# A change to a kernel

A Trainium2 kernel in Tile for eight cores. Each change is traced through the code before it is run; then its result is given, and at the end why.

## The inputs

From the reference program:

~~~python
D_MODEL = 1024
BATCH = 1
SEQ = 1024
DEPTH = 1
GRID_W = 64
CTX_LEN = 256
MIX_WIDTH = D_MODEL
POOL_WIDTH = MIX_WIDTH // 2
N_POOL_GROUPS = 4
POOL_GROUP_DIM = POOL_WIDTH // N_POOL_GROUPS
POOL_WINDOWS = (2, 4, 8, 16)
ATTN_WIDTH = MIX_WIDTH - POOL_WIDTH
N_HEADS = 8
HEAD_DIM = ATTN_WIDTH // N_HEADS
NA_KH = 8
NA_KW = 16
NA_QB = 16
NA_KB = 32
NA_NCB = GRID_W // NA_QB
D_FF = 4 * D_MODEL
N_MOD = 6
EPS = 1e-6
kernel_name = 'hybrid_pool_natten_dit_block'
_drawn_inputs = setup_float32
def setup_float32(seed: int = 0) -> dict:
    key = jax.random.key(0)
    ks = jax.random.split(key, 17)
    D = D_MODEL
    nrm = jax.random.normal
    return {
        'x': nrm(ks[0], (BATCH, SEQ, D), jnp.float32),
        'c': nrm(ks[1], (BATCH, D), jnp.float32),
        'ctx': nrm(ks[2], (BATCH, CTX_LEN, D), jnp.float32),
        'c_ctx': nrm(ks[3], (D,), jnp.float32),
        'w_mod': nrm(ks[4], (DEPTH, D, N_MOD * D), jnp.float32) * (0.5 * D ** -0.5),
        'b_mod': nrm(ks[5], (DEPTH, N_MOD * D), jnp.float32) * 0.02,
        'g_pre_mix': 1.0 + 0.1 * nrm(ks[6], (DEPTH, D), jnp.float32),
        'g_post_mix': 1.0 + 0.1 * nrm(ks[7], (DEPTH, D), jnp.float32),
        'g_pre_mlp': 1.0 + 0.1 * nrm(ks[8], (DEPTH, D), jnp.float32),
        'g_post_mlp': 1.0 + 0.1 * nrm(ks[9], (DEPTH, D), jnp.float32),
        'w_in': nrm(ks[10], (DEPTH, D, POOL_WIDTH + 3 * ATTN_WIDTH), jnp.float32) * D ** -0.5,
        'pool_w': nrm(ks[11], (DEPTH, N_POOL_GROUPS, POOL_GROUP_DIM, POOL_GROUP_DIM), jnp.float32) * POOL_GROUP_DIM ** -0.5,
        'pool_scale': 1.0 + 0.1 * nrm(ks[12], (DEPTH, POOL_WIDTH), jnp.float32),
        'rpb': 0.1 * nrm(ks[13], (DEPTH, N_HEADS, 2 * NA_KH - 1, 2 * NA_KW - 1), jnp.float32),
        'w_out': nrm(ks[14], (DEPTH, MIX_WIDTH, D), jnp.float32) * MIX_WIDTH ** -0.5,
        'w_mlp_in': nrm(ks[15], (DEPTH, D, D_FF), jnp.float32) * D ** -0.5,
        'w_mlp_out': nrm(ks[16], (DEPTH, D_FF, D), jnp.float32) * D_FF ** -0.5,
    }
def setup_float32(seed=0):
    import zlib
    import numpy as np
    out = dict(_drawn_inputs(seed))
    spreads = {}
    factors = {'rpb': 8.0}
    for name, (base, spread) in spreads.items():
        noise = np.random.default_rng([zlib.crc32(name.encode()), seed]).standard_normal(out[name].shape)
        drawn = base * np.exp(spread * noise) if base else spread * noise
        out[name] = __import__('jax').numpy.asarray(drawn.astype(out[name].dtype))
    for name, factor in factors.items():
        out[name] = (out[name] * factor).astype(out[name].dtype)
    return out
def setup_inputs():
    return {k: jnp.asarray(v).astype(jnp.bfloat16) for k, v in setup_float32(0).items()}
~~~

## The kernel

This version passes the check below.

~~~python
from concourse import mybir, bass
from concourse.replica_groups import get_cc_xor_peer_info
import numpy as np
import ml_dtypes
from contextlib import ExitStack
BF = mybir.dt.bfloat16
F32 = mybir.dt.float32
AF = mybir.ActivationFunctionType
OP = mybir.AluOpType
AX = mybir.AxisListType
BFNP = ml_dtypes.bfloat16
G8 = [list(range(8))]
NEG = -1.0e30
DBG = False
def input_shard_spec():
    return {
        "w_mlp_in": (None, None, "hbm"),
        "w_mlp_out": (None, "hbm", None),
        "rpb": (None, ("core_a", "core_b", "hbm"), None, None),
        "ctx": (None, ("core_a", "core_b", "hbm"), None),
    }
def _mask_tables():
    tok = np.arange(1024)
    row, col = tok // 64, tok % 64
    qh = np.zeros((64, 1024), np.float32)
    km = np.zeros((64, 1024), np.float32)
    for r in range(16):
        qh[r] = row == r
        rs = min(max(r - 4, 0), 8)
        km[r] = np.where((row >= rs) & (row < rs + 8), 0.0, NEG)
    grp = [0, 1, 2, 0]
    for n in range(4):
        kc0 = min(max(16 * n - 8, 0), 32)
        for qc in range(16):
            i = 16 + grp[n] * 16 + qc
            qg = 16 * n + qc
            qs = min(max(qg - 8, 0), 48)
            qh[i] += (col == qg)
            inblk = (col >= kc0) & (col < kc0 + 32)
            ok = (col >= qs) & (col < qs + 16)
            km[i] = np.where(inblk, np.where(ok, 0.0, NEG), km[i])
    qh = qh.reshape(64, 2, 8, 4, 16).transpose(0, 1, 3, 4, 2).reshape(64, 1024)
    return np.stack([qh, km]).astype(BFNP)
def _pool_tables():
    out = np.zeros((4, 128, 400), np.float32)
    for g, w in enumerate((2, 4, 8, 16)):
        lo = w // 2
        hi = w - 1 - lo
        B = np.zeros((1024, 1024), np.float32)
        for t in range(1024):
            s, e = max(t - lo, 0), min(t + hi + 1, 1024)
            B[s:e, t] = 1.0 / (e - s)
            B[t, t] -= 1.0
        out[g, :, 0:128] = B[0:128, 0:128]
        out[g, :, 128:256] = B[128:256, 128:256]
        out[g, :, 256:384] = B[896:1024, 896:1024]
        out[g, :, 384:392] = B[0:128, 128:136]
        out[g, :, 392:400] = B[256:384, 248:256]
    return out.astype(BFNP)
def kernel(tc, ins, outs):
    nc = tc.nc
    out = outs[0]
    V, S, P, T, SY = nc.vector, nc.scalar, nc.gpsimd, nc.tensor, nc.sync
    x, win, wmod = ins["x"], ins["w_in"], ins["w_mod"]
    pid = nc.partition_id()
    mask_d = nc.inline_tensor(_mask_tables(), name="mask_d")
    pool_d = nc.inline_tensor(_pool_tables(), name="pool_d")
    id_d = nc.inline_tensor(np.eye(128).astype(BFNP), name="id_d")
    def dbg(name, ap, dt=BF):
        if DBG:
            shp = [int(s) for s in ap.shape]
            d = nc.dram_tensor("dbg_" + name, shp, dt)
            SY.dma_start(out=d.ap() if hasattr(d, "ap") else d[tuple(slice(None) for _ in shp)], in_=ap)
    with tc.sbuf_pool(name="sb", bufs=1) as sb, tc.sbuf_pool(name="wk", bufs=3) as wk, ExitStack() as late_ps:
        ps1 = ExitStack()
        order = ExitStack()
        order.enter_context(tc.manual_schedule(engines={mybir.EngineType.PE, mybir.EngineType.DVE, mybir.EngineType.Activation}))
        pbig = ps1.enter_context(tc.psum_pool(name="pbig", bufs=2))
        psm = ps1.enter_context(tc.psum_pool(name="psm", bufs=4))
        def big(name):
            return pbig.tile([128, 2, 512], F32, name=name, tag="big")
        def sm(shape, dt, name):
            return psm.tile(shape, dt, name=name, tag="sm")
        def gated(i, g):
            if g is not None:
                tc.add_manual_dep(i.ins, g.ins.name, mybir.DependencyInfo(mybir.DependencyClass.Sync, mybir.DependencyReason.DATA), reason="order of the loads")
        ident = sb.tile([128, 128], BF, name="ident")
        crow = sb.tile([16, 128], BF, name="crow")
        xown = sb.tile([128, 1024], BF, name="xown")
        S.dma_start(out=crow[0:8, :], in_=ins["c"].rearrange("o (a p) -> (o a) p", p=128))
        SY.dma_start(out=xown[:], in_=x[0].rearrange("(q r t) d -> r q t d", q=4, r=8, t=32)[bass.ds(pid, 1)])
        S.dma_start(out=crow[8:16, :], in_=ins["c_ctx"].rearrange("(a p) -> a p", p=128))
        S.dma_start(out=ident[:], in_=id_d[:, :])
        wm1 = sb.tile([128, 8, 256], BF, name="wm1")
        SY.dma_start(out=wm1[:], in_=wmod[0, :, bass.ds(pid * 256, 256)].rearrange("(k p) n -> p k n", p=128))
        cown = sb.tile([32, 1024], BF, name="cown")
        SY.dma_start(out=cown[:], in_=ins["ctx"][0])
        vrow = sb.tile([84, 128], BF, name="vrow")
        SY.dma_start(out=vrow[0:48, :], in_=ins["b_mod"].rearrange("o (a p) -> (o a) p", p=128))
        SY.dma_start(out=vrow[48:56, :], in_=ins["g_pre_mix"].rearrange("o (a p) -> (o a) p", p=128))
        Esb = sb.tile([23, 64], BF, name="Esb")
        V.memset(Esb[:], 0.0)
        SY.dma_start(out=Esb[4:19, 16:47], in_=ins["rpb"][0, 0])
        wi = sb.tile([128, 8, 256], BF, name="wi")
        for i, base in enumerate((512, 0, 1024, 1536)):
            SY.dma_start(out=wi[:, :, 64 * i:64 * i + 64],
                         in_=win[0, :, bass.ds(pid * 64 + base, 64)].rearrange("(k p) n -> p k n", p=128))
        Ed = nc.dram_tensor("Ed", [23, 64], BF)
        Td = nc.dram_tensor("Td", [48, 736], BF)
        SY.dma_start(out=Ed[:, :], in_=Esb[:])
        for i, nm in enumerate(("g_post_mix", "g_pre_mlp", "g_post_mlp")):
            SY.dma_start(out=vrow[56 + 8 * i:64 + 8 * i, :], in_=ins[nm].rearrange("o (a p) -> (o a) p", p=128))
        SY.dma_start(out=vrow[80:84, :], in_=ins["pool_scale"].rearrange("o (a p) -> (o a) p", p=128))
        nhalf = sb.tile([128, 1], F32, name="nhalf")
        P.memset(nhalf[:], -0.5)
        epsb = sb.tile([128, 1], F32, name="epsb")
        P.memset(epsb[:], 1e-6)
        warm = sb.tile([128, 1], F32, name="warm")
        S.activation(warm[:], epsb[:], AF.Exp)
        kTc = sb.tile([128, 256], BF, name="kTc")
        P.memset(kTc[64:128, :], 0.0)
        def rstd_of(ss, n, name):
            b_ = sb.tile([n, 2], F32, name=name + "_b")
            V.tensor_scalar(b_[:, 0:1], ss[:, 0:1], 1.0 / 1024, 1e-6, OP.mult, OP.add)
            V.scalar_tensor_tensor(b_[:, 1:2], ss[:, 1:2], 1.0 / 1024, b_[:, 0:1], OP.mult, OP.add)
            rs = sb.tile([n, 1], F32, name=name + "_rs")
            P.tensor_tensor(rs[:], b_[:, 1:2], nhalf[0:n, :], OP.pow)
            return rs
        def sumsq(src, n, name):
            ss = sb.tile([n, 2], F32, name=name + "_ss")
            jk = sb.tile([128, 2, 512], BF, name=name + "_jk", tag="jk")
            S.activation(jk[0:n, 0, :], src[:, 0:512], AF.Square, accum_out=ss[:, 0:1])
            V.scalar_tensor_tensor(jk[0:n, 1, :], src[:, 512:1024], 1.0, src[:, 512:1024], OP.mult, OP.mult, accum_out=ss[:, 1:2])
            return ss
        hot = sb.tile([128, 512], BF, name="hot", tag="yr")
        V.memset(hot[:], 1.0)
        phot = big("phot")
        def heat(n):
            for _ in range(n):
                T.matmul(phot[:, 0, :], lhsT=hot[:, 0:128], rhs=hot[:], start=True, stop=True)
        heat(5)
        pt = sm([128, 16], BF, "p_sil")
        T.transpose(pt[:], crow[:], ident[0:16, 0:16])
        heat(5)
        cf = sb.tile([128, 16], F32, name="cf")
        V.tensor_copy(cf[:], pt[:])
        cneg = sb.tile([128, 16], F32, name="cneg")
        V.tensor_scalar(cneg[:], cf[:], -1.0, 80.0, OP.mult, OP.min)
        cex = sb.tile([128, 16], F32, name="cex")
        S.activation(cex[:], cneg[:], AF.Exp)
        xss = sumsq(xown, 128, "nx")
        rx = rstd_of(xss, 128, "nx")
        V.tensor_scalar(cex[:], cex[:], 1.0, None, OP.add)
        V.reciprocal(cex[:], cex[:])
        sT = sb.tile([128, 2, 8], BF, name="sT")
        V.tensor_tensor(sT[:].rearrange("p a b -> p (a b)"), cex[:], cf[:], OP.mult)
        m1 = sb.tile([128, 4], F32, name="m1")
        m1all = sb.tile([128, 8, 4], F32, name="m1all")
        pm1 = sm([128, 2, 2], F32, "p_m1")
        for j in range(2):
            for k in range(8):
                T.matmul(pm1[:, j, :], lhsT=wm1[:, k, 128 * j:128 * j + 128], rhs=sT[:, :, k], start=(k == 0), stop=(k == 7))
        S.activation(m1[:], pm1[:].rearrange("p a b -> p (a b)"), AF.Copy)
        xn = sb.tile([128, 1024], BF, name="xn", tag="xa")
        V.tensor_scalar(xn[:], xown[:], rx[:, 0:1], None, OP.mult)
        xs = sb.tile([128, 4, 8, 32], BF, name="xs")
        for hf in range(2):
            p = sm([128, 8, 64], BF, "p_x")
            for k in range(8):
                T.transpose(p[:, k, :], xn[64 * hf:64 * hf + 64, 128 * k:128 * k + 128], ident[64 * hf:64 * hf + 64, 64 * hf:64 * hf + 64])
            for s_ in range(2):
                if hf == 0:
                    V.tensor_copy(xs[:, s_, :, :], p[:, :, 32 * s_:32 * s_ + 32])
                else:
                    gx = S.activation(xs[:, 2 + s_, :, :], p[:, :, 32 * s_:32 * s_ + 32], AF.Copy)
        vec = sb.tile([128, 84], F32, name="vec")
        pv = sm([128, 56], BF, "p_v")
        T.transpose(pv[:], vrow[0:56, :], ident[0:56, 0:56])
        V.tensor_copy(vec[:, 0:56], pv[:])
        heat(12)
        css = sumsq(cown, 32, "nc")
        rc = rstd_of(css, 32, "nc")
        xT = sb.tile([128, 4, 8, 8, 32], BF, name="xT", tag="xg")
        cT = sb.tile([128, 8, 8, 32], BF, name="cT")
        cs = sb.tile([128, 8, 32], BF, name="cs")
        qT = sb.tile([128, 1024], BF, name="qT")
        kT = sb.tile([128, 1024], BF, name="kT")
        for t, o in enumerate((15, 7, -1)):
            SY.dma_start(
                out=bass.AP(Td[:, :].tensor, t * 16 * 736, [[32, 23], [736, 16], [1, 32]]),
                in_=bass.AP(Ed[:, :].tensor, 16 + o, [[64, 23], [-1, 16], [1, 32]]))
        gated(SY.dma_start(out=qT[64:128, :], in_=mask_d[0, :, :]), gx)
        gated(SY.dma_start(out=kT[64:128, :], in_=mask_d[1, :, :]), gx)
        bias = sb.tile([128, 2, 3, 384], BF, name="bias")
        for a in range(2):
            for t in range(3):
                SY.dma_start(out=bias[:, a, t, :],
                             in_=bass.AP(Td[:, :].tensor, t * 16 * 736 + (11, 7)[a] * 32,
                                         [[736, 16], [-32, 8], [1, 384]]))
        ptab = sb.tile([128, 400], BF, name="ptab")
        with tc.collective(replica_groups=G8, shared_outs=[m1all[:], xT[:, 0], xT[:, 1], xT[:, 2], xT[:, 3], cT[:]], sems=6) as cc:
            cc.remote_dma_broadcast_einops(m1all[:], m1[:], remote_sem=cc.sems[0], repeat="R p f -> S p R f")
            for q in range(4):
                cc.remote_dma_broadcast_einops(xT[:, q].rearrange("p r k t -> p r (k t)"), xs[:, q].rearrange("p k t -> p (k t)"),
                                               remote_sem=cc.sems[1 + q], repeat="R p f -> S p R f")
            cc.wait_inc(cc.sems[0], 16, acquire=[m1all[:]])
            mm = sb.tile([128, 16, 2], F32, name="mm")
            V.tensor_tensor(mm[:], m1all[:].rearrange("p r (j v) -> p (r j) v", v=2),
                            vec[:, 0:16].rearrange("p (a o) -> p a o", o=1).to_broadcast([128, 16, 2]), OP.add)
            av = sb.tile([128, 8, 2], F32, name="av")
            V.scalar_tensor_tensor(av[:], mm[:, 8:16, :], 1.0,
                                   vec[:, 48:56].rearrange("p (a o) -> p a o", o=1).to_broadcast([128, 8, 2]), OP.add, OP.mult)
            wa = sb.tile([128, 8, 256], BF, name="wa")
            wc = sb.tile([128, 8, 128], BF, name="wc")
            for k in range(8):
                if k % 3 == 2:
                    S.activation(wa[:, k, :], wi[:, k, :], AF.Copy, scale=av[:, k, 0:1])
                else:
                    V.tensor_scalar(wa[:, k, :], wi[:, k, :], av[:, k, 0:1], None, OP.mult)
                if k == 0:
                    shb = sb.tile([128, 8, 2], BF, name="shb")
                    V.tensor_copy(shb[:], mm[:, 0:8, :])
            cn = sb.tile([32, 1024], BF, name="cn")
            V.tensor_scalar(cn[:], cown[:], rc[:, 0:1], None, OP.mult)
            def shifts():
                psh = sm([128, 3], F32, "p_sh")
                for c_, lo, n in ((0, 0, 1), (1, 128, 2)):
                    for k in range(8):
                        T.matmul(psh[:, c_:c_ + n], lhsT=wi[:, k, lo:lo + 128], rhs=shb[:, k, 0:n], start=(k == 0), stop=(k == 7))
                V.tensor_copy(shf[:], psh[:])
            shf = sb.tile([128, 3], F32, name="shf")
            for k in range(8):
                if k % 2:
                    S.activation(wc[:, k, :], wi[:, k, 128:256], AF.Copy, scale=av[:, k, 1:2])
                else:
                    P.tensor_scalar(wc[:, k, :], wi[:, k, 128:256], av[:, k, 1:2], None, OP.mult)
            for q in range(4):
                cc.wait_inc(cc.sems[1 + q], 16, acquire=[xT[:, q]])
            uT = sb.tile([128, 1024], BF, name="uT")
            vn = sb.tile([128, 4, 16, 32], BF, name="vn")
            VU = sb.tile([128, 4, 6, 64], BF, name="VU")
            Vc = sb.tile([128, 2, 64], BF, name="Vc")
            vTc = sb.tile([128, 256], BF, name="vTc")
            pps = {}
            def projB(q, evac=True):
                pB = pps[q] = sm([128, 256], F32, "projB")
                for k in range(8):
                    T.matmul(pB[:], lhsT=wa[:, k, 128:256], rhs=xT[:, q, :, k, :], start=(k == 0), stop=(k == 7))
                if evac:
                    projBe(q)
            def projBe(q):
                pB = pps[q]
                S.activation(kT[0:64, 256 * q:256 * q + 256], pB[0:64, :], AF.Identity, bias=shf[0:64, 1:2])
                pv_ = pB[64:128, :]
                S.activation(vn[64:128, 0::3, 4 * q:4 * q + 4, :], pv_.rearrange("p (r n c) -> p n r c", n=2, c=32), AF.Identity, bias=shf[64:128, 1:2])
                for n in (1, 2):
                    S.activation(vn[64:128, n, 4 * q:4 * q + 4, :], pv_.rearrange("p (r c) -> p r c", c=64)[:, :, 16 * n - 8:16 * n + 24],
                                 AF.Identity, bias=shf[64:128, 1:2])
            def projA(q, evac=True):
                pA = pps["A", q] = sm([128, 256], F32, "projA")
                for k in range(8):
                    T.matmul(pA[:], lhsT=wa[:, k, 0:128], rhs=xT[:, q, :, k, :], start=(k == 0), stop=(k == 7))
                if evac:
                    projAe(q)
            def projAe(q):
                pA = pps["A", q]
                V.tensor_scalar(qT[0:64, :].rearrange("p (a c r) -> p a r c", a=2, r=8)[:, q // 2, 4 * (q % 2):4 * (q % 2) + 4, :],
                                pA[0:64, :].rearrange("p (r c) -> p r c", c=64), shf[0:64, 0:1], 0.125, OP.add, OP.mult)
                V.tensor_scalar(uT[64:128, 256 * q:256 * q + 256], pA[64:128, :], shf[64:128, 0:1], None, OP.add)
            def transV(q):
                p = sm([128, 4, 64], BF, "p_v")
                for n in range(4):
                    T.transpose(p[:, n, :], vn[64:128, n, 4 * q:4 * q + 4, :].rearrange("p a b -> p (a b)"), ident[64:128, 64:128])
                V.tensor_copy(VU[:, q, 0:4], p[:])
            def transU(q):
                p = sm([128, 2, 64], BF, "p_u")
                for b in range(2):
                    T.transpose(p[:, b, :], uT[64:128, 256 * q + 128 * b:256 * q + 128 * b + 128], ident[64:128, 64:128])
                V.tensor_copy(VU[:, q, 4:6], p[:])
            projB(0, False)
            shifts()
            projBe(0)
            projA(0)
            p = sm([128, 8, 32], BF, "p_cx")
            for k in range(8):
                T.transpose(p[:, k, :], cn[:, 128 * k:128 * k + 128], ident[0:32, 0:32])
            V.tensor_copy(cs[:], p[:])
            cc.remote_dma_broadcast_einops(cT[:].rearrange("p r k t -> p r (k t)"), cs[:].rearrange("p k t -> p (k t)"),
                                           remote_sem=cc.sems[5], repeat="R p f -> S p R f")
            cc.wait_inc(cc.sems[5], 16, acquire=[cT[:]])
            projB(1)
            projA(1)
            transV(0)
            transU(0)
            projB(2)
            transV(1)
            transU(1)
        gated(SY.dma_start(out=ptab[:], in_=pool_d[bass.ds(pid // 2, 1), :, :].rearrange("a p n -> p (a n)")), gx)
        wm2 = sb.tile([128, 8, 512], BF, name="wm2", tag="wa8")
        for k in range(4):
            gated(SY.dma_start(out=wm2[:, 2 * k:2 * k + 2, :],
                               in_=wmod[0, 256 * k:256 * k + 256, bass.ds(pid * 512 + 2048, 512)].rearrange("(k p) n -> p k n", p=128)), gx)
        pw = sb.tile([64, 8, 128], BF, name="pw")
        gated(SY.dma_start(out=pw[:], in_=ins["pool_w"][0].rearrange("g (h c) d -> c (g h) d", h=2)), gx)
        wo = sb.tile([128, 8, 1024], BF, name="wo")
        def loadwo(k, g):
            gated(SY.dma_start(out=wo[:, 2 * k:2 * k + 2, :], in_=ins["w_out"][0, 256 * k:256 * k + 256, :].rearrange("(k p) n -> p k n", p=128)), g)
        for k in range(3):
            loadwo(k, gx)
        xres = sb.tile([128, 1024], BF, name="xres")
        xv = x[0].rearrange("(a r n q) d -> a n q r d", a=2, r=8, n=4, q=16)
        pc = sm([128, 256], F32, "p_c")
        for k in range(8):
            T.matmul(pc[:], lhsT=wc[:, k, :], rhs=cT[:, :, k, :], start=(k == 0), stop=(k == 7))
        S.activation(kTc[0:64, :], pc[0:64, :], AF.Identity, bias=shf[0:64, 2:3])
        S.activation(vTc[64:128, :], pc[64:128, :], AF.Identity, bias=shf[64:128, 2:3])
        transV(2)
        def ctxV():
            p = sm([128, 2, 64], BF, "p_vc")
            T.transpose(p[:, 0, :], vTc[64:128, 64:192], ident[64:128, 64:128])
            T.transpose(p[0:64, 1, :], vTc[64:128, 0:64], ident[64:128, 64:128])
            T.transpose(p[64:128, 1, :], vTc[64:128, 192:256], ident[64:128, 64:128])
            V.tensor_copy(Vc[:], p[:])
        send = sb.tile([64, 8, 128], BF, name="send")
        dsend = sb.tile([64, 8, 128], BF, name="dsend")
        def pool_d_(a):
            p = sm([64, 512], F32, "p_d")
            ub = lambda b: VU[:, b // 2, 4 + b % 2, :]
            for bl in range(4):
                b = 4 * a + bl
                t0 = 0 if b == 0 else (256 if b == 7 else 128)
                T.matmul(p[:, 128 * bl:128 * bl + 128], lhsT=ub(b), rhs=ptab[:, t0:t0 + 128], start=True, stop=False)
                if b > 0:
                    T.matmul(p[:, 128 * bl:128 * bl + 8], lhsT=ub(b - 1), rhs=ptab[:, 384:392], start=False, stop=(b == 7))
                if b < 7:
                    T.matmul(p[:, 128 * bl + 120:128 * bl + 128], lhsT=ub(b + 1), rhs=ptab[:, 392:400], start=False, stop=True)
            return V.tensor_copy(dsend[:, 4 * a:4 * a + 4, :].rearrange("p n (q r) -> p n q r", r=8),
                                 p[:].rearrange("p (r n q) -> p n q r", r=8, n=4))
        drecv = sb.tile([64, 8, 128], BF, name="drecv")
        recv = sb.tile([64, 8, 128], BF, name="recv")
        m2 = sb.tile([128, 4], F32, name="m2")
        m2all = sb.tile([128, 8, 4], F32, name="m2all")
        mv = sb.tile([128, 32], F32, name="mv")
        gg = sb.tile([128, 3, 8], BF, name="gg")
        GG = sb.tile([128, 3, 1024], BF, name="GG")
        Gd = nc.dram_tensor("Gd", [24, 128], BF)
        def mod2():
            pv2 = sm([128, 84], BF, "p_v2")
            T.transpose(pv2[:], vrow[:], ident[0:84, 0:84])
            V.tensor_copy(vec[:, 56:84], pv2[:, 56:84])
            pm2 = sm([128, 4], F32, "p_m2")
            for j in range(4):
                for k in range(8):
                    T.matmul(pm2[:, j:j + 1], lhsT=wm2[:, k, 128 * j:128 * j + 128], rhs=sT[:, 0, k:k + 1], start=(k == 0), stop=(k == 7))
            V.tensor_copy(m2[:], pm2[:])
        def exchange():
            with tc.collective(replica_groups=G8, shared_outs=[m2all[:], drecv[:]], sems=2) as cc:
                cc.remote_dma_broadcast_einops(m2all[:], m2[:], remote_sem=cc.sems[0], repeat="R p f -> S p R f")
                cc.remote_dma_broadcast_einops(drecv[:], dsend[:], remote_sem=cc.sems[1], rearrange="R p S f -> S p R f")
                cc.wait_inc(cc.sems[0], 16, acquire=[m2all[:]])
                cc.wait_inc(cc.sems[1], 16, acquire=[drecv[:]])
        PG = []
        def loadG(i, g=None):
            gated(SY.dma_start(out=GG[:, i, :], in_=bass.AP(Gd[:, :].tensor, 1024 * i, [[0, 128], [1, 1024]])), g)
        def gains():
            V.tensor_tensor(mv[:], m2all[:].rearrange("p r j -> p (r j)"), vec[:, 16:48], OP.add)
            V.tensor_tensor(gg[:, 0, :], mv[:, 0:8], vec[:, 56:64], OP.mult)
            V.scalar_tensor_tensor(gg[:, 1, :], mv[:, 16:24], 1.0, vec[:, 64:72], OP.add, OP.mult)
            V.tensor_tensor(gg[:, 2, :], mv[:, 24:32], vec[:, 72:80], OP.mult)
        def gainsT():
            PG.append(sm([24, 128], BF, "p_gg"))
            T.transpose(PG[0][:], gg[:].rearrange("p a b -> p (a b)"), ident[:])
        def gainsD():
            grow = sb.tile([24, 128], BF, name="grow")
            V.tensor_copy(grow[:], PG[0][:])
            SY.dma_start(out=Gd[:, :], in_=grow[:])
            for i in range(2):
                loadG(i)
        gat = xT[:].rearrange("p q r k t -> p (q r k t)").rearrange("p (j h f) -> p j h f", j=8, h=2)
        W1 = sb.tile([128, 8, 8, 256], BF, name="W1")
        W2 = sb.tile([128, 16, 1024], BF, name="W2")
        def loadW1(c_, g):
            gated(SY.dma_start(out=W1[:, c_], in_=ins["w_mlp_in"][0, :, 256 * c_:256 * c_ + 256].rearrange("(k p) n -> p k n", p=128)), g)
        def loadW2(k, g):
            gated(SY.dma_start(out=W2[:, 2 * k:2 * k + 2, :],
                               in_=ins["w_mlp_out"][0, 256 * k:256 * k + 256, :].rearrange("(k p) n -> p k n", p=128)), g)
        qv = qT[:].rearrange("p (a n t) -> p a n t", a=2, n=4)
        kv = kT[:].rearrange("p (r c) -> p r c", c=64)
        KC0 = (0, 8, 24, 32)
        MX = {}
        SC, PR, SU, RI, PTP, PO, OB, PT = {}, {}, {}, {}, {}, {}, {}, {}
        def qk(j):
            a, n = j // 4, j % 4
            t = (0, 1, 1, 2)[n]
            k0 = 4 * a
            lq = qv[:, a, n]
            sc = SC[j] = big("sc")
            kk = lambda r0, r1: kv[:, k0 + r0:k0 + r1, KC0[n]:KC0[n] + 32]
            T.matmul(sc[:, 0, 0:256], lhsT=lq, rhs=kk(0, 8), start=True, stop=False)
            T.matmul(sc[:, 0, 0:256], lhsT=ident[:], rhs=bias[:, a, t, 0:256], start=False, stop=True)
            T.matmul(sc[:, 0, 256:320], lhsT=lq, rhs=kTc[:, 0:64], start=True, stop=True)
            T.matmul(sc[:, 1, 0:128], lhsT=lq, rhs=kk(8, 12), start=True, stop=False)
            T.matmul(sc[:, 1, 0:128], lhsT=ident[:], rhs=bias[:, a, t, 256:384], start=False, stop=True)
            T.matmul(sc[:, 1, 128:320], lhsT=lq, rhs=kTc[:, 64:256], start=True, stop=True)
            if j >= 2:
                for i in range(2 if j >= 4 else 1):
                    T.matmul(sc[:, i, 320:512], lhsT=ident[:], rhs=qT[:, 0:192], start=True, stop=True)
        def maxm(j):
            mx = MX[j] = wk.tile([128, 1], F32, name="mx", tag="mx")
            V.tensor_reduce(mx[:], SC[j][:, :, 0:320], AX.XY, OP.max, negate=True)
        def soft(j):
            mx = MX[j]
            pr = PR[j] = wk.tile([128, 2, 320], BF, name="pr", tag="pr")
            su = SU[j] = wk.tile([128, 1], F32, name="su", tag="su")
            return S.activation(pr[:], SC[j][:, :, 0:320], AF.Exp, bias=mx[:, 0:1], accum_out=su[:, 0:1])
        def ptr(j):
            pr = PR[j]
            ptp = PTP[j] = sm([128, 5, 128], BF, "ptp")
            T.transpose(ptp[:, 0, :], pr[:, 0, 0:128], ident[:])
            T.transpose(ptp[:, 1, :], pr[:, 0, 128:256], ident[:])
            T.transpose(ptp[:, 2, :], pr[:, 1, 0:128], ident[:])
            T.transpose(ptp[:, 3, :], pr[:, 1, 128:256], ident[:])
            T.transpose(ptp[0:64, 4, :], pr[:, 0, 256:320], ident[:])
            T.transpose(ptp[64:128, 4, :], pr[:, 1, 256:320], ident[:])
        def pvm(j):
            a, n = j // 4, j % 4
            pT = PT[j]
            po = PO[j] = sm([128, 64], F32, "p_o")
            vch = [VU[:, a, n, :], VU[:, a + 1, n, :], VU[:, a + 2, n, :], Vc[:, 0, :], Vc[:, 1, :]]
            for i in range(5):
                T.matmul(po[:], lhsT=pT[:, i, :], rhs=vch[i], start=(i == 0), stop=(i == 4))
        def ptc(j):
            pT = PT[j] = wk.tile([128, 5, 128], BF, name="pT", tag="pT")
            V.tensor_copy(pT[:], PTP[j][:])
        def obm(j):
            ob = OB[j] = wk.tile([128, 64], BF, name="ob", tag="ob")
            S.activation(ob[:], PO[j][:], AF.Copy, scale=RI[j][:, 0:1])
        def otr(j):
            pot = sm([64, 128], F32, "p_ot")
            T.matmul(pot[:], lhsT=OB[j][:], rhs=ident[:], start=True, stop=True)
            return S.activation(send[:, j, :], pot[:], AF.Copy)
        def rec(j):
            ri = RI[j] = wk.tile([128, 1], F32, name="ri", tag="ri")
            V.reciprocal(ri[:], SU[j][:])
        mixT = sb.tile([128, 4, 128], BF, name="mixT")
        mixA = sb.tile([128, 4, 128], BF, name="mixA")
        COLS = ((0, 512), (512, 768), (768, 1024))
        pmx = []
        def wo_alloc(i):
            if i < 2:
                t = pbig.tile([128, 512], F32, name="pmx", tag="big")
            else:
                t = sm([128, 512], F32, "pmx")
            pmx.append(t[:, 0:(512, 256, 256)[i]])
        def wo_pool(i, k0, k1):
            for k in range(k0, k1):
                T.matmul(pmx[i], lhsT=mixT[:, k, :], rhs=wo[:, k, COLS[i][0]:COLS[i][1]], start=(k == 0), stop=False)
        def poolmix():
            for g in range(4):
                for h in range(2):
                    T.matmul(py[:, g, :], lhsT=pw[:, 2 * g + h, :], rhs=drecv[:, 2 * g + h, :], start=(h == 0), stop=(h == 1))
            V.tensor_tensor(mixT[:], py[:], vec[:, 80:84].rearrange("p (a o) -> p a o", o=1).to_broadcast([128, 4, 128]), OP.mult)
        for j in range(8):
            qk(j)
            maxm(j)
            if j >= 3:
                otr(j - 3)
            if j >= 2:
                pvm(j - 2)
                obm(j - 2)
            if j == 1:
                ctxV()
                projA(2, False)
            if j == 2:
                projB(3, False)
            if j == 3:
                projA(3, False)
            if j == 5:
                pool_d_(1)
                exchange()
            if j == 6:
                gainsT()
            if j >= 1:
                ptr(j - 1)
                rec(j - 1)
                ptc(j - 1)
            if j == 1:
                projAe(2)
            if j == 3:
                projAe(3)
                mod2()
                transU(2)
            if j == 4:
                transV(3)
                transU(3)
                pool_d_(0)
            if j == 5:
                gains()
            if j == 6:
                gainsD()
            gs = soft(j)
            if j == 2:
                projBe(3)
            if j == 5:
                loadwo(3, gs)
                gated(SY.dma_start(out=xres[:], in_=xv[bass.ds(pid // 4, 1), bass.ds(pid % 4, 1)]), gs)
            if j == 6:
                loadW1(0, gs)
        py = sm([128, 4, 128], F32, "p_y")
        poolmix()
        otr(5)
        pvm(6)
        obm(6)
        ptr(7)
        rec(7)
        ptc(7)
        otr(6)
        wo_alloc(0)
        wo_pool(0, 0, 2)
        pvm(7)
        obm(7)
        wo_pool(0, 2, 4)
        gl = otr(7)
        wo_alloc(1)
        wo_pool(1, 0, 4)
        wo_alloc(2)
        wo_pool(2, 0, 4)
        phot = sm([128, 512], F32, "phot2")
        for _ in range(3):
            T.matmul(phot[:], lhsT=ident[:], rhs=wo[:, 0, 0:512], start=True, stop=True)
        with tc.collective(replica_groups=G8, shared_outs=[recv[:]], sems=1) as cc:
            cc.remote_dma_broadcast_einops(recv[:], send[:], remote_sem=cc.sems[0], rearrange="R p S f -> S p R f")
            cc.wait_inc(cc.sems[0], 16, acquire=[recv[:]])
        rv2 = recv[:].rearrange("p (g h) t -> p h g t", h=2)
        V.tensor_copy(mixA[0:64, :, :], rv2[:, 0])
        gate = V.tensor_copy(mixA[64:128, :, :], rv2[:, 1])
        for c_ in range(1, 5):
            loadW1(c_, gate)
        for i, (lo, hi) in enumerate(COLS):
            for k in range(4):
                T.matmul(pmx[i], lhsT=mixA[:, k, :], rhs=wo[:, 4 + k, lo:hi], start=False, stop=(k == 3))
        warm2 = sb.tile([128, 1], F32, name="warm2")
        tc.add_manual_dep(S.activation(warm2[:], nhalf[:], AF.Sqrt, scale=-1.0).ins, gl.ins.name,
                          mybir.DependencyInfo(mybir.DependencyClass.NoSync, mybir.DependencyReason.DATA), reason="table after the last exp")
        def sd_of(ssb, b_, name):
            sd = sb.tile([128, 1], F32, name=name + "_sd")
            S.activation(sd[:], ssb, AF.Sqrt, scale=1.0 / 1024, bias=b_[:, 0:1])
            return sd
        def b_of(ssa, name):
            b_ = sb.tile([128, 1], F32, name=name + "_b")
            V.tensor_scalar(b_[:], ssa, 1.0 / 1024, 1e-6, OP.mult, OP.add)
            return b_
        def recip(sd, name):
            rs = sb.tile([128, 1], F32, name=name + "_rs")
            V.reciprocal(rs[:], sd[:])
            return rs
        x1 = sb.tile([128, 1024], BF, name="x1")
        h2 = sb.tile([128, 2, 8, 129], BF, name="h2")
        V.tensor_copy(h2[:, 0, :, 128], mv[:, 8:16])
        jk = sb.tile([128, 1024], BF, name="pm_jk", tag="jk")
        jk3 = sb.tile([128, 512], BF, name="pm_jk3")
        sy = sb.tile([128, 3], F32, name="pm_sy")
        s2 = sb.tile([128, 3], F32, name="pm_s2")
        yg = sb.tile([128, 1024], BF, name="pm_yg", tag="t1")
        xa = sb.tile([128, 1024], BF, name="xa", tag="xa")
        bs = sb.tile([128, 4], F32, name="pm_bs")
        C0, C1, C2 = [slice(lo, hi) for lo, hi in COLS]
        for i, c_ in enumerate((C0, C1, C2)):
            S.activation(jk[:, c_], pmx[i], AF.Square, accum_out=sy[:, i:i + 1])
            V.tensor_tensor(yg[:, c_], pmx[i], GG[:, 0, c_], OP.mult)
            if i == 0:
                V.tensor_scalar(bs[:, 0:1], sy[:, 0:1], 1.0 / 1024, 1e-6, OP.mult, OP.add)
            if i == 1:
                V.scalar_tensor_tensor(bs[:, 1:2], sy[:, 1:2], 1.0 / 1024, bs[:, 0:1], OP.mult, OP.add)
        r1 = recip(sd_of(sy[:, 2:3], bs[:, 1:2], "pm"), "pm")
        yr = sb.tile([128, 512], BF, name="pm_yr", tag="yr")
        V.scalar_tensor_tensor(x1[:, C0], yg[:, C0], r1[:, 0:1], xres[:, C0], OP.mult, OP.add)
        for i, c_ in enumerate((C1, C2)):
            S.activation(yr[:, 256 * i:256 * i + 256], yg[:, c_], AF.Copy, scale=r1[:, 0:1])
            V.tensor_tensor(x1[:, c_], yr[:, 256 * i:256 * i + 256], xres[:, c_], OP.add)
        S.activation(jk[:, C0], x1[:, C0], AF.Square, accum_out=s2[:, 0:1])
        P.tensor_tensor(xa[:, C0], x1[:, C0], GG[:, 1, C0], OP.mult)
        V.scalar_tensor_tensor(jk3[:, 0:256], x1[:, C1], 1.0, x1[:, C1], OP.mult, OP.mult, accum_out=s2[:, 1:2])
        S.activation(jk[:, C2], x1[:, C2], AF.Square, accum_out=s2[:, 2:3])
        V.tensor_tensor(xa[:, C1], x1[:, C1], GG[:, 1, C1], OP.mult)
        V.tensor_scalar(bs[:, 2:3], s2[:, 1:2], 1.0 / 1024, 1e-6, OP.mult, OP.add)
        V.scalar_tensor_tensor(bs[:, 3:4], s2[:, 0:1], 1.0 / 1024, bs[:, 2:3], OP.mult, OP.add)
        sd2 = sd_of(s2[:, 2:3], bs[:, 3:4], "n2")
        V.tensor_tensor(xa[:, C2], x1[:, C2], GG[:, 1, C2], OP.mult)
        r2 = recip(sd2, "n2")
        dg = sb.tile([128, 128], BF, name="dg")
        V.tensor_scalar(dg[:], ident[:], r2[:, 0:1], None, OP.mult)
        ph2 = sm([128, 512], F32, "phot3")
        for _ in range(13):
            T.matmul(ph2[:], lhsT=ident[:], rhs=wo[:, 0, 0:512], start=True, stop=True)
        for hf in range(4):
            p = sm([128, 2, 128], F32, "p_h2")
            for k in range(2):
                c0 = 256 * hf + 128 * k
                T.matmul(p[:, k, :], lhsT=xa[:, c0:c0 + 128], rhs=dg[:], start=True, stop=True)
            if hf % 2 == 0:
                S.activation(h2[:, 0, 2 * hf:2 * hf + 2, 0:128], p[:], AF.Copy)
            else:
                V.tensor_copy(h2[:, 0, 2 * hf:2 * hf + 2, 0:128], p[:])
        order.close()
        ps1.close()
        pz = late_ps.enter_context(tc.psum_pool(name="pz", bufs=8, reuse_waits="tile"))
        def z(shape, dt, name):
            return pz.tile(shape, dt, name=name, tag="z")
        def pair(cc, dst, src, sem):
            for arm in tc.SwitchCoreId([mybir.EngineType.Pool], n=128):
                p = get_cc_xor_peer_info(arm.logical, 1)
                cc.remote_dma(dst, src, remote_sem=sem, pid=p.peer_pid, routing_id=p.peer_routing_id, dma_engine_mask=p.peer_dma_mask)
        ypr = sb.tile([128, 1024], BF, name="ypr")
        ysd = sb.tile([128, 1024], BF, name="ysd")
        fin = sb.tile([128, 2, 512], BF, name="fin")
        with tc.collective(replica_groups=G8, shared_outs=[h2[:, 1], ypr[:], xT[:]], sems=16) as cc:
            pair(cc, h2[:, 1].rearrange("p a b -> p (a b)"), h2[:, 0].rearrange("p a b -> p (a b)"), cc.sems[0])
            cc.wait_inc(cc.sems[0], 16, acquire=[h2[:, 1]])
            act = sb.tile([128, 16, 2, 128], BF, name="act", tag="wa8")
            NOWN = 4
            gtile = sb.tile([128, 1], BF, name="gtile")
            gw = V.tensor_copy(gtile[:], h2[:, 1, 0, 0:1])
            for c_ in range(5, 8):
                loadW1(c_, gw)
            loadG(2, gw)
            for k in range(8):
                loadW2(k, gw)
            def mlp1(m, lo, hi):
                w = lambda k: W1[:, m // 2, k, 128 * (m % 2):128 * (m % 2) + 128]
                ph = z([128, 2, 129], F32, "p_h")
                for k in range(8):
                    T.matmul(ph[:, 0:hi - lo, :], lhsT=w(k), rhs=h2[:, lo:hi, k, :], start=(k == 0), stop=(k == 7))
                rl = wk.tile([128, 2, 128], BF, name="rl", tag="rl")
                sp = wk.tile([128, 1], F32, name="sp", tag="sp")
                V.tensor_copy(sp[:], ph[:, 0, 128:129])
                S.activation(rl[:, 0:hi - lo, :], ph[:, 0:hi - lo, 0:128], AF.Relu, bias=sp[:, 0:1])
                V.tensor_tensor(act[:, m, lo:hi, :], rl[:, 0:hi - lo, :], rl[:, 0:hi - lo, :], OP.mult)
            for m in range(NOWN):
                mlp1(m, 0, 1)
            for m in range(NOWN, 16):
                mlp1(m, 0, 2)
            for m in range(NOWN):
                mlp1(m, 1, 2)
            pq = [z([128, 512], F32, "mlp2") for _ in range(2)]
            for hf in range(2):
                for m in range(16):
                    T.matmul(pq[hf][:], lhsT=act[:, m, 1, :], rhs=W2[:, m, 512 * hf:512 * hf + 512], start=(m == 0), stop=(m == 15))
            V.tensor_copy(ysd[:, 0:512], pq[0][:])
            S.activation(ysd[:, 512:1024], pq[1][:], AF.Copy)
            pair(cc, ypr[:], ysd[:], cc.sems[1])
            cc.wait_inc(cc.sems[1], 16, acquire=[ypr[:]])
            cols = ((0, 512), (512, 768), (768, 1024))
            py_ = [z([128, 512], F32, "mlp2o") for _ in cols]
            Gy = GG[:, 2, :]
            ssy = sb.tile([128, 3], F32, name="py_ss")
            jky = sb.tile([128, 2, 512], BF, name="py_jk", tag="jk")
            yg = sb.tile([128, 1024], BF, name="py_yg", tag="t1")
            bsum = sb.tile([128, 1], F32, name="py_b1")
            for i, (lo, hi) in enumerate(cols):
                pb = py_[i][:, 0:hi - lo]
                for m in range(16):
                    T.matmul(pb, lhsT=act[:, m, 0, :], rhs=W2[:, m, lo:hi], start=(m == 0), stop=(m == 15))
                    if m == 13:
                        T.matmul(pb, lhsT=ident[:], rhs=ypr[:, lo:hi], start=False, stop=False)
                S.activation(jky[:, 0, 0:hi - lo], pb, AF.Square, accum_out=ssy[:, i:i + 1])
                if i < 2:
                    V.tensor_tensor(yg[:, lo:hi], pb, Gy[:, lo:hi], OP.mult)
                if i == 1:
                    b0 = b_of(ssy[:, 0:1], "py")
                    V.scalar_tensor_tensor(bsum[:], ssy[:, 1:2], 1.0 / 1024, b0[:], OP.mult, OP.add)
            rs = recip(sd_of(ssy[:, 2:3], bsum, "py"), "py")
            yr = sb.tile([128, 512], BF, name="py_yr", tag="yr")
            S.activation(yr[:, 0:256], yg[:, 512:768], AF.Copy, scale=rs[:, 0:1])
            S.activation(yr[:, 256:512], py_[2][:, 0:256], AF.Copy, scale=rs[:, 0:1])
            V.scalar_tensor_tensor(fin[:, 0, :], yg[:, 0:512], rs[:, 0:1], x1[:, 0:512], OP.mult, OP.add)
            V.tensor_tensor(fin[:, 1, 0:256], yr[:, 0:256], x1[:, 512:768], OP.add)
            V.tensor_tensor(yg[:, 768:1024], yr[:, 256:512], Gy[:, 768:1024], OP.mult)
            V.tensor_tensor(fin[:, 1, 256:512], yg[:, 768:1024], x1[:, 768:1024], OP.add)
            for arm in tc.SwitchCoreId([mybir.EngineType.Pool], n=128):
                r = arm.logical % 8
                if r == 0:
                    for q in range(1, 8):
                        rr = get_cc_xor_peer_info(arm.logical - r + q, q)
                        for h in range(2):
                            cc.wait_inc(cc.sems[2 * q + h], bin(rr.peer_dma_mask).count("1"), acquire=[gat[:, q, h, :]])
                else:
                    p = get_cc_xor_peer_info(arm.logical, r)
                    for h in range(2):
                        cc.remote_dma(gat[:, r, h, :], fin[:, h, :], remote_sem=cc.sems[2 * r + h], pid=p.peer_pid, routing_id=p.peer_routing_id, dma_engine_mask=p.peer_dma_mask)
        ov = out[0].rearrange("(a r n q) d -> a n q r d", a=2, r=8, n=4, q=16)
        for j in range(8):
            src = fin[:] if j == 0 else gat[:, j]
            SY.dma_start(out=ov[j // 4, j % 4], in_=src.rearrange("p h f -> p (h f)"))
~~~

## The check

Each version is built for the chip and then run in the instruction-level simulator with its race detector on. The run must end, and the outputs must be finite and agree with the reference within bounds. A version can fail by a data race, a semaphore race, a deadlock, NaN or inf, wrong values, a read of memory that it has not written, or a refusal by the build. The simulator fills memory that was never written with NaN and refuses most reads of bytes that still belong to an earlier tile. Tile gives a tile its slot at its first write; tiles of one tag take their slots in the order in which the code first writes them, while other ready work may be reordered; a deadlock over slots is found when the kernel is built.

## Change 1, to the kernel above

~~~diff
--- before.py
+++ after.py
@@ -353,12 +353,18 @@
                 for k in range(8):
                     T.matmul(pm2[:, j:j + 1], lhsT=wm2[:, k, 128 * j:128 * j + 128], rhs=sT[:, 0, k:k + 1], start=(k == 0), stop=(k == 7))
             V.tensor_copy(m2[:], pm2[:])
-        def exchange():
-            with tc.collective(replica_groups=G8, shared_outs=[m2all[:], drecv[:]], sems=2) as cc:
-                cc.remote_dma_broadcast_einops(m2all[:], m2[:], remote_sem=cc.sems[0], repeat="R p f -> S p R f")
-                cc.remote_dma_broadcast_einops(drecv[:], dsend[:], remote_sem=cc.sems[1], rearrange="R p S f -> S p R f")
-                cc.wait_inc(cc.sems[0], 16, acquire=[m2all[:]])
-                cc.wait_inc(cc.sems[1], 16, acquire=[drecv[:]])
+        exch = ExitStack()
+        XC = []
+        def exchange1():
+            cc = exch.enter_context(tc.collective(replica_groups=G8, shared_outs=[m2all[:], drecv[:]], sems=2))
+            XC.append(cc)
+            cc.remote_dma_broadcast_einops(m2all[:], m2[:], remote_sem=cc.sems[0], repeat="R p f -> S p R f")
+            cc.wait_inc(cc.sems[0], 16, acquire=[m2all[:]])
+        def exchange2():
+            cc = XC[0]
+            cc.remote_dma_broadcast_einops(drecv[:], dsend[:], remote_sem=cc.sems[1], rearrange="R p S f -> S p R f")
+            cc.wait_inc(cc.sems[1], 16, acquire=[drecv[:]])
+            exch.close()
         PG = []
         def loadG(i, g=None):
             gated(SY.dma_start(out=GG[:, i, :], in_=bass.AP(Gd[:, :].tensor, 1024 * i, [[0, 128], [1, 1024]])), g)
@@ -477,8 +483,8 @@
                 projA(3, False)
             if j == 5:
                 pool_d_(1)
-                exchange()
-            if j == 6:
+                exchange2()
+            if j == 5:
                 gainsT()
             if j >= 1:
                 ptr(j - 1)
@@ -489,14 +495,15 @@
             if j == 3:
                 projAe(3)
                 mod2()
+                exchange1()
                 transU(2)
             if j == 4:
                 transV(3)
                 transU(3)
                 pool_d_(0)
+            if j == 4:
+                gains()
             if j == 5:
-                gains()
-            if j == 6:
                 gainsD()
             gs = soft(j)
             if j == 2:
@@ -504,8 +511,6 @@
             if j == 5:
                 loadwo(3, gs)
                 gated(SY.dma_start(out=xres[:], in_=xv[bass.ds(pid // 4, 1), bass.ds(pid % 4, 1)]), gs)
-            if j == 6:
-                loadW1(0, gs)
         py = sm([128, 4, 128], F32, "p_y")
         poolmix()
         otr(5)
@@ -534,7 +539,7 @@
         rv2 = recv[:].rearrange("p (g h) t -> p h g t", h=2)
         V.tensor_copy(mixA[0:64, :, :], rv2[:, 0])
         gate = V.tensor_copy(mixA[64:128, :, :], rv2[:, 1])
-        for c_ in range(1, 5):
+        for c_ in range(4):
             loadW1(c_, gate)
         for i, (lo, hi) in enumerate(COLS):
             for k in range(4):
@@ -621,7 +626,7 @@
             NOWN = 4
             gtile = sb.tile([128, 1], BF, name="gtile")
             gw = V.tensor_copy(gtile[:], h2[:, 1, 0, 0:1])
-            for c_ in range(5, 8):
+            for c_ in range(4, 8):
                 loadW1(c_, gw)
             loadG(2, gw)
             for k in range(8):
@@ -689,6 +694,8 @@
                     for h in range(2):
                         cc.remote_dma(gat[:, r, h, :], fin[:, h, :], remote_sem=cc.sems[2 * r + h], pid=p.peer_pid, routing_id=p.peer_routing_id, dma_engine_mask=p.peer_dma_mask)
         ov = out[0].rearrange("(a r n q) d -> a n q r d", a=2, r=8, n=4, q=16)
-        for j in range(8):
-            src = fin[:] if j == 0 else gat[:, j]
-            SY.dma_start(out=ov[j // 4, j % 4], in_=src.rearrange("p h f -> p (h f)"))
+        ovh = out[0].rearrange("(a r n q) (h f) -> h a n q r f", a=2, r=8, n=4, q=16, h=2)
+        for h in range(2):
+            for j in range(8):
+                src = fin[:, h, :] if j == 0 else gat[:, j, h, :]
+                (SY, S)[j % 2].dma_start(out=ovh[h, j // 4, j % 4], in_=src)
~~~

### Trace

1. The hunks in order.
 - `exchange()` becomes `exchange1()` (opens the collective, broadcasts `m2`, waits on `sems[0]`) and `exchange2()` (sends `dsend`, waits on `sems[1]`, closes through `exch`).
 - At j=5, `exchange2()` replaces `exchange()`, and `gainsT()` moves from j=6 to j=5 (tag `sm`, `p_gg`).
 - At j=3, `exchange1()` follows `mod2()`. `gains()` moves from j=5 to j=4 and `gainsD()` from j=6 to j=5.
 - `loadW1(0, gs)` goes. `gate` now gates chunks 0 to 3 and `gw` gates chunks 4 to 7.
 - The output DMAs become sixteen half-row transfers through `ovh`, alternating on `SY` and `S`.

2. `exchange1`: is `m2` complete before it is sent? `mod2()` ends with `V.tensor_copy(m2[:], pm2[:])`, and `exchange1()` is traced on the next line. The broadcast reads the tile `m2`, so it is ordered after that copy. `wm2` was loaded behind `gx`, and `sT` dates from the start. Closed.

3. Who writes `m2all` before `gains()` at j=4? The remote broadcasts of all eight cores, counted by `cc.wait_inc(cc.sems[0], 16, acquire=[m2all[:]])` at j=3. The acquire names the whole tile, so the read `m2all[:]` in `gains` depends on it. The collective is still open at that read. The first collective has the same structure: `mm` is computed from `m1all` after its acquire and before later sends on other semaphores. The other operands are `vec[:, 16:48]` (copied in the prologue through column 55) and `vec[:, 56:80]` (copied in `mod2`, j=3). Closed by the acquire and by program order.

4. Semaphores. `sems=2` is kept. `sems[0]` receives only the `m2` broadcast and is waited on once at 16. `sems[1]` receives only the `drecv` transfers and is waited on once at 16. Could an early peer raise `sems[1]` before this core has waited on `sems[0]`? It could, yet that increments a separate semaphore, so neither wait is met by the wrong increments. A peer's write to `drecv` may land from j=3 of this core onward. `drecv` is allocated with its own name in a `bufs=1` pool, has no earlier writer or reader, and is listed in `shared_outs` when the collective opens. Its only reader, `poolmix`, comes after the loop and after the acquire.

5. `dsend` is written during the open collective: `pool_d_(0)` at j=4 writes `dsend[:, 0:4, :]` and `pool_d_(1)` at j=5 writes `dsend[:, 4:8, :]`. `exchange2()` is called after `pool_d_(1)`, so the send follows both copies. Nothing before it reads `dsend`. `XC[0]` was appended at j=3, so the name exists. `exch.close()` runs at j=5, and the next collective opens only after the loop, so contexts do not overlap.

6. Can the cores wait in a circle? DVE order is manual. At j=3 it copies `m2` and then the `transU(2)` output; at j=4 it copies for `transV(3)`, `transU(3)` and `pool_d_(0)`, then stands in `gains()` until the eight `m2` arrive. A core's `m2` needs only local matmuls and nothing from any peer's `m2all`. Pool then runs: open, send `m2`, wait 16, send `dsend`, wait 16. `dsend`'s second half needs DVE past `gains()`, which needs only `sems[0]`. No Pool wait at j=3 depends on anything later. PE and ACT at j=4 depend on DVE work already traced. No cycle.

7. PSUM slots, tag `sm`, four of them. First writes at j=4: pot(1), p_o(2), ptp(3), p_v, p_u, p_d. Every one has its evacuation before the iteration ends. At j=5: pot(2), p_o(3), p_d, p_gg, ptp(4). Evacuations in code order: pot(2) by ACT in `otr`, p_o(3) by ACT in `obm`, p_d by DVE in `pool_d_`, ptp(4) by DVE in `ptc`, then p_gg by DVE in `gainsD`. So p_gg outlives only one later allocation, ptp(4). When ptp(4) is first written, pot(2), p_o(3) and p_d all have readers earlier in the code. At j=6, pot(3) and p_o(4) need slots whose readers are already traced, p_gg included. At j=3, `projA(3)` stays live over ptp(2) and ends in `projAe(3)` before `mod2`, as in the unchanged order. At j=6 and 7 one allocation fewer exists than formerly. No slot waits on a reader placed later.

8. `gainsT` at j=5 reads `gg`, written by `gains` at j=4: DVE before PE, tracked. `PG[0]` exists before `gainsD` in the same iteration (`gainsD` follows `ptc`). `gainsD` writes `grow`, then `Gd`, then loads `GG[:, 0]` and `GG[:, 1]`. Those loads read DRAM tensor `Gd` after its write. The Trainium skill's DMA page says a shared queue does not order a dependent DMA and a completion wait is needed. Here both accesses are to one tracked tensor in the same relation as before, merely one trip earlier, and Tile generates the wait. `loadG(2, gw)` is later still.

9. Weight chunks: `range(4)` under `gate` covers 0 to 3, `range(4, 8)` under `gw` covers 4 to 7. `mlp1` reads `W1[:, m // 2]` for m from 0 to 15, chunks 0 to 7, all traced after both loops. First trips m=0..3 use chunks 0 and 1, m=4..7 use 2 and 3, m=15 uses 7. No chunk is unwritten or loaded twice. The removed `gs` gate protected no data: `W1` is a private tile with no earlier user.

10. Output shapes. `ovh` has dimensions h=2, a=2, n=4, q=16, r=8, f=512; indexing three leaves [16, 8, 512]. Source is [128, 512], the partition index being q*8+r, as the former pair [16, 8, 1024] and [128, 1024] had it. Row is a*512 + r*64 + n*16 + q, column h*512 + f. `fin[:, h, :]` and `gat[:, j, h, :]` hold column half h. j=1 gives a=0, n=1; j=7 gives a=1, n=3; h=0 and h=1 cover disjoint columns. The sixteen destinations are disjoint, so running on two queues orders nothing that matters.

11. Does the ACT queue see `gat` before it lands? On core 0 each `wait_inc` acquires `gat[:, q, h, :]`, and the DMA reads exactly that slice, so the dependency from the acquire applies whichever engine issues. `S.dma_start` is used already for `crow` and `ident`, and the skill lists DMAs issued from ACT as HWDGE. Plain copies with no cast are legal there. Other cores read old `xT` bytes, which were written by the first collective, so nothing unwritten is read. `fin` halves are written in full before any of these DMAs.

12. Weighing. The riskiest new access is the DVE read of `m2all` at j=4 inside a collective that stays open two iterations, closed by the `acquire=[m2all[:]]` of `sems[0]`. Next is the longer-lived p_gg, closed by the count in step 7. Residual doubt rests on holding a collective open through an `ExitStack`. The forecast is a pass.

Verdict before the run: it passes the check (chance of passing: 86 in 100).

### Result

The version passed the check.

## Why change 1 passed

A near version read memory that it had not written, or went out of bounds:

~~~text
concourse.bass_interp.WorkerFailure: Worker process crashed during simulation: 1 (exit code 1), 2 (exit code 1), 3 (exit code 1), 4 (exit code 1), 5 (exit code 1), 6 (exit code 1), 7 (exit code 1), 8 (exit code 1)
Worker 1 raised RuntimeError: Attempt to read data for sbuf tensor m2all_463 (id: 64) accessed memory that's uninitialized
(The other workers' errors are in this exception's `raised`, and on stderr.)
~~~

From that version to this one:

~~~diff
--- before.py
+++ after.py
@@ -354,10 +354,16 @@
                     T.matmul(pm2[:, j:j + 1], lhsT=wm2[:, k, 128 * j:128 * j + 128], rhs=sT[:, 0, k:k + 1], start=(k == 0), stop=(k == 7))
             V.tensor_copy(m2[:], pm2[:])
-        def exchange():
-            with tc.collective(replica_groups=G8, shared_outs=[m2all[:], drecv[:]], sems=2) as cc:
-                cc.remote_dma_broadcast_einops(m2all[:], m2[:], remote_sem=cc.sems[0], repeat="R p f -> S p R f")
-                cc.remote_dma_broadcast_einops(drecv[:], dsend[:], remote_sem=cc.sems[1], rearrange="R p S f -> S p R f")
-                cc.wait_inc(cc.sems[0], 16, acquire=[m2all[:]])
-                cc.wait_inc(cc.sems[1], 16, acquire=[drecv[:]])
+        exch = ExitStack()
+        XC = []
+        def exchange1():
+            cc = exch.enter_context(tc.collective(replica_groups=G8, shared_outs=[m2all[:], drecv[:]], sems=2))
+            XC.append(cc)
+            cc.remote_dma_broadcast_einops(m2all[:], m2[:], remote_sem=cc.sems[0], repeat="R p f -> S p R f")
+            cc.wait_inc(cc.sems[0], 16, acquire=[m2all[:]])
+        def exchange2():
+            cc = XC[0]
+            cc.remote_dma_broadcast_einops(drecv[:], dsend[:], remote_sem=cc.sems[1], rearrange="R p S f -> S p R f")
+            cc.wait_inc(cc.sems[1], 16, acquire=[drecv[:]])
+            exch.close()
         PG = []
         def loadG(i, g=None):
@@ -478,5 +484,5 @@
             if j == 5:
                 pool_d_(1)
-                exchange()
+                exchange2()
             if j == 5:
                 gainsT()
@@ -490,4 +496,5 @@
                 projAe(3)
                 mod2()
+                exchange1()
                 transU(2)
             if j == 4:
~~~

The easiest place to break is the first read of `m2all`, in `gains()`, which this change moves to j=4: `V.tensor_tensor(mv[:], m2all[:].rearrange("p r j -> p (r j)"), vec[:, 16:48], OP.add)`. Nothing but the `m2` broadcasts writes `m2all`. The line that keeps the read right is `exchange1()` at j=3, right after `mod2()`. It issues the broadcast and declares `cc.wait_inc(cc.sems[0], 16, acquire=[m2all[:]])` one trip before `gains()`.

The rule, from the tools' settled facts, is that `wait_inc`, as called here, executes nothing itself. Of the reads and writes of the acquired buffer, only the later ones wait for the count. A read coded earlier is therefore not held. Each of eight senders adds 2, so 16 means that every slice has landed.

The near version differs only in the collective. `gains()` stood at j=4 there too, but the whole `exchange()` ran at j=5. Its message, a read of `m2all_463` that "accessed memory that's uninitialized", fits that order: the read came before any broadcast or acquire had been coded. The message does not name the reading instruction, but this `tensor_tensor` is the tile's only reader in the code. Sending `dsend` later, in `exchange2()`, leaves `poolmix` behind its own acquire on `sems[1]`.

On a chip. No chip run of this version is shown, and a pass in the simulator leaves that open.

The trace in hindsight. The forecast was right, and step 3 decided it: the acquire at j=3 stands before the read at j=4. Step 6 is false in "Pool then runs: open, send m2, wait 16, send dsend, wait 16": both `wait_inc` calls are declarations and hold no engine, so Pool has no such waits at these calls; the readers of `m2all` and `drecv` wait. The absence of a cycle still follows, since `m2` needs no peer's `m2all`. Step 7 is false in "At j=6 and 7 one allocation fewer exists": only j=6 loses one, `p_gg`; j=7 has `pot(4)`, `p_o(5)` and `ptp(6)` in both versions. The result settles step 12's doubt about a collective held open through `ExitStack`. Step 12's "longer-lived p_gg" holds only against the neighbouring tiles: against the version before, its span is unchanged, since it outlives one later allocation in both, `ptp(5)` at j=6 before and `ptp(4)` at j=5 now. The trace named no fault.

To carry over. When a read of a remotely written buffer moves earlier, check that the broadcast and the `wait_inc` that acquires the buffer are coded before it, since only later accesses wait.
